# A change to a kernel

A Trainium2 kernel in Tile. Each change is traced through the code before it is run; then its result is given, and at the end why.

## The inputs

From the reference program:

~~~python
D_MODEL = 1024
BATCH = 1
SEQ = 1024
DEPTH = 1
CHUNK = 64
HEAD_DIM = 64
M_HEADS = 4
R_HEADS = 6
W_HEADS = 6
M_WIDTH = M_HEADS * HEAD_DIM
R_WIDTH = R_HEADS * HEAD_DIM
W_WIDTH = W_HEADS * HEAD_DIM
MIX_WIDTH = M_WIDTH + R_WIDTH + W_WIDTH
CONV_WIDTH = 4
W_LORA = 64
A_LORA = 64
G_LORA = 128
D_FF = -(-8 * D_MODEL // (3 * 256)) * 256
M_COLS = 4 * M_WIDTH + 2 * M_HEADS
R_COLS = 4 * R_WIDTH
W_COLS = 3 * W_WIDTH + W_LORA + A_LORA + G_LORA
P_COLS = M_COLS + R_COLS + W_COLS
RMS_EPS = 1e-6
HEAD_LN_EPS = 1e-5
RWKV_LN_EPS = 64e-5
ROPE_BASE = 10000.0
M_INIT = -1e30
kernel_name = "hybrid_mlstm_retention_rwkv7_trunk"
_first_inputs = setup_inputs
_narrow_inputs = setup_inputs
~~~

The reference program's inputs, by name, type and shape:

~~~text
x: float32 [1, 1024, 1024]
w_in: float32 [1, 1024, 3976]
ln1_g: float32 [1, 1024]
ln2_g: float32 [1, 1024]
lnf_g: float32 [1024]
m_conv: float32 [1, 4, 512]
m_b_i: float32 [1, 4]
m_b_f: float32 [1, 4]
m_ln_g: float32 [1, 256]
rw_mu: float32 [1, 1408]
rw_w0: float32 [1, 384]
rw_w_up: float32 [1, 64, 384]
rw_a0: float32 [1, 384]
rw_a_up: float32 [1, 64, 384]
rw_g_up: float32 [1, 128, 384]
rw_k_k: float32 [1, 384]
rw_k_a: float32 [1, 384]
rw_r_k: float32 [1, 384]
rw_ln_g: float32 [1, 384]
rw_ln_b: float32 [1, 384]
w_out: float32 [1, 1024, 1024]
w_gate: float32 [1, 1024, 2816]
w_up: float32 [1, 1024, 2816]
w_down: float32 [1, 2816, 1024]
~~~

## The kernel

This version passes the check below. Parts that the changes do not touch are left out, as marked.

~~~python
import math
from contextlib import ExitStack
import numpy as np
import concourse.bass as bass
import concourse.tile as tile
from concourse import mybir
from concourse._compat import with_exitstack
F32 = mybir.dt.float32
F32R = mybir.dt.float32r
AF = mybir.ActivationFunctionType
ALU = mybir.AluOpType
AX = mybir.AxisListType
PSUM = bass.MemoryType.PSUM
DRAM = bass.MemoryType.DRAM
P = 128
T = 1024
D = 1024
HF = 512
KT = 8
DH = 64
NC64 = 16
D_FF = 2816
FT = D_FF // P
EDEC = math.exp(-0.5)
M_INIT = -1e30
RMS_EPS = 1e-6
VEC = {}
_n = 0
for _name, _w in (
    ("ln1_g", 8), ("ln2_g", 8), ("lnf_g", 8), ("mu", 11), ("w0", 3), ("a0", 3), ("k_k", 3), ("k_a", 3),
    ("r_k", 3), ("ln_g", 3), ("ln_b", 3), ("m_ln_g", 2), ("conv", 16), ("b_i", 1), ("b_f", 1),
):
    VEC[_name] = (_n, _n + _w)
    _n += _w
NVEC = _n
CST = {}
_n = 0
for _name, _w in (
    ("ident", 128), ("bones", 128), ("ind", 2), ("mask_k", 64), ("mask_r", 64), ("reset", 256), ("causal", 128), ("tri", 128),
    ("qdec", 6), ("kdec", 6), ("cdec", 3), ("eps", 16),
):
    CST[_name] = (_n, _n + _w)
    _n += _w
NCST = _n
@with_exitstack
def trunk_kernel(ctx: ExitStack, tc: tile.TileContext, a: dict, out: bass.AP):
    nc = tc.nc
    V, S, G, PE, SY = nc.vector, nc.scalar, nc.gpsimd, nc.tensor, nc.sync
    const = ctx.enter_context(tc.tile_pool(name="const", bufs=1))
    act = ctx.enter_context(tc.tile_pool(name="act", bufs=4))
    dram = ctx.enter_context(tc.tile_pool(name="dram", bufs=1, space=DRAM))
    wp = ctx.enter_context(tc.tile_pool(name="wp", bufs=2))
    ev = ctx.enter_context(tc.tile_pool(name="ev", bufs=4))
    ps_a = ctx.enter_context(tc.tile_pool(name="ps_a", bufs=2, space=PSUM))
    ps_m = ctx.enter_context(tc.tile_pool(name="ps_m", bufs=2, space=PSUM))
    ps_c = ctx.enter_context(tc.tile_pool(name="ps_c", bufs=2, space=PSUM))
    ps_t = ctx.enter_context(tc.tile_pool(name="ps_t", bufs=2, space=PSUM))
    def acc_tile():
        return ps_a.tile([P, HF], F32, name="acc", tag="acc")
    def misc_tile():
        return ps_m.tile([P, HF], F32, name="misc", tag="misc")
    def chain_tile():
        return ps_c.tile([P, HF], F32, name="chain", tag="chain")
    def att_tile():
        return ps_t.tile([P, HF], F32, name="att", tag="att")
    vec = const.tile([P, NVEC], F32, name="vec")
    SY.dma_start(out=vec, in_=a["vec"])
    def vc(name, i=0):
        lo = VEC[name][0] + i
        return vec[:, lo:lo + 1]
    def cc(name):
        lo, hi = CST[name]
        return cst[:, lo:hi]
    def split_hi(hi, src, scale=1.0):
        S.activation(hi, src, AF.Copy, scale=scale)
    def split_lo(lo, src, hi, eng=None):
        (eng or V).tensor_tensor(lo, src, hi.bitcast(F32), ALU.subtract)
    def w_raw(src):
        raw = wp.tile([P, KT, P], F32, name="wraw", tag="wraw")
        SY.dma_start(out=raw, in_=src)
        return raw
    def w_split(raw, eng=None):
        hi = wp.tile([P, 1056], F32R, name="whi", tag="whi")[:, 0:1024].rearrange("p (k c) -> p k c", k=KT)
        lo = wp.tile([P, 1056], F32R, name="wlo", tag="wlo")[:, 0:1024].rearrange("p (k c) -> p k c", k=KT)
        for ks in (slice(0, 4), slice(4, 8)):
            split_hi(hi[:, ks], raw[:, ks])
            split_lo(lo[:, ks], raw[:, ks], hi[:, ks], eng)
        return hi, lo
    def load_w(src, eng=None):
        return w_split(w_raw(src), eng)
    def three(ps, hi, lo, xh, xl):
        for k in range(KT):
            PE.matmul(ps, lhsT=hi[:, k, :], rhs=xh[:, k, :], start=(k == 0), stop=False)
            PE.matmul(ps, lhsT=hi[:, k, :], rhs=xl[:, k, :], start=False, stop=False)
            PE.matmul(ps, lhsT=lo[:, k, :], rhs=xh[:, k, :], start=False, stop=(k == KT - 1))
    def rms_stats(pool, acc, ntt, tag, dst):
        ps = misc_tile()
        for t in range(ntt):
            PE.matmul(ps[:, t:t + 1], lhsT=acc[:, t * P:(t + 1) * P], rhs=ones1, start=True, stop=True)
        ms = pool.tile([P, KT], F32, name="ms", tag=f"ms{tag}")
        V.tensor_scalar(ms[:, :ntt], ps[:, :ntt], 1.0 / D, RMS_EPS, ALU.mult, ALU.add)
        G.tensor_tensor(dst[:, :ntt], ms[:, :ntt], neghalf[:, :ntt], ALU.pow)
    def rms_expand(ps, rstd, t0, n):
        for t in range(n):
            PE.matmul(ps[:, t * P:(t + 1) * P], lhsT=rstd[:, t0 + t:t0 + t + 1].broadcast_to([P, P]),
                      rhs=ident, start=True, stop=True)
    two = (0, 1)
    y_dram = [dram.tile([HF, D], F32, name=f"y_dram{h}", tag=f"y_dram{h}") for h in two]
    gate_dram = [dram.tile([KT, P, HF], F32, name=f"gate_dram{h}", tag=f"gate_dram{h}") for h in two]
    add_dram = [dram.tile([3, P, HF], F32, name=f"add_dram{h}", tag=f"add_dram{h}") for h in two]
    mqk_dram = [dram.tile([4, P, HF], F32, name=f"mqk_dram{h}", tag=f"mqk_dram{h}") for h in two]
    rqk_dram = [dram.tile([6, P, HF], F32, name=f"rqk_dram{h}", tag=f"rqk_dram{h}") for h in two]
    v_dram = [dram.tile([HF, 640], F32, name=f"v_dram{h}", tag=f"v_dram{h}") for h in two]
    GT = const.tile([P, 2, KT, 4], F32, name="GT")
    rstd = const.tile([P, KT], F32, name="rstd_x")
    rdec = const.tile([P, KT, 6], F32, name="rdec")
    RS = const.tile([P, T], F32, name="RS")
    def rows_of(q):
        return slice(q * 64, (q + 1) * 64)
    ph1 = ctx.enter_context(ExitStack())
    sb = ph1.enter_context(tc.tile_pool(name="sb", bufs=1, reuse_waits="tile"))
    at = ph1.enter_context(tc.tile_pool(name="at", bufs=1, reuse_waits="tile"))
    NT = 11
    def tmp(shape=None, name="t"):
        t = sb.tile([P, 520], F32, name=name, tag="t", bufs=NT)
        if shape is None:
            return t[:, 0:HF]
        n = int(np.prod(shape[1:]))
        v = t[:shape[0], 0:n]
        if len(shape) == 3:
            v = v.rearrange("p (a b) -> p a b", b=shape[2])
        return v
    def etmp(n=HF, name="e"):
        return ev.tile([P, 520], F32, name=name, tag="ev")[:, 0:n]
    xh = [act.tile([P, KT, HF], F32R, name="act", tag="act") for _ in two]
    xl = [act.tile([P, KT, HF], F32R, name="act", tag="act") for _ in two]
    raw0 = w_raw(a["w_cm"][0])
    sqa = [tmp(name="sqa") for _ in two]
    cst = const.tile([P, NCST], F32, name="cst")
    for h in range(2):
        sl = slice(h * HF, (h + 1) * HF)
        for k in range(KT):
            xt = etmp(name="xt")
            SY.dma_start(out=xt, in_=a["xT"][:, k, sl])
            S.activation(xh[h][:, k, :], xt, AF.Copy, scale=vc("ln1_g", k))
            V.scalar_tensor_tensor(xl[h][:, k, :], in0=xt, scalar=vc("ln1_g", k),
                                   in1=xh[h][:, k, :].bitcast(F32), op0=ALU.mult, op1=ALU.subtract)
            if k == 0:
                S.activation(sqa[h], xt, AF.Square)
            else:
                sq = tmp(name="sq")
                S.activation(sq, xt, AF.Square)
                G.tensor_tensor(sqa[h], sqa[h], sq, ALU.add)
        if h == 0:
            first_w = w_split(raw0)
            SY.dma_start(out=cst, in_=a["cst"])
    ident = cc("ident")
    neghalf = const.tile([P, 16], F32, name="neghalf")
    G.memset(neghalf, -0.5)
    ones1 = const.tile([P, 1], F32, name="ones1")
    G.memset(ones1, 1.0)
    omu = const.tile([P, 11], F32, name="omu")
    V.tensor_scalar(omu, vec[:, VEC["mu"][0]:VEC["mu"][1]], -1.0, 1.0, ALU.mult, ALU.add)
    hka = const.tile([P, 3], F32, name="hka")
    V.tensor_scalar(hka, vec[:, VEC["k_a"][0]:VEC["k_a"][1]], 0.5, None, ALU.mult)
    oka = const.tile([P, 3], F32, name="oka")
    V.tensor_scalar(oka, vec[:, VEC["k_a"][0]:VEC["k_a"][1]], -0.5, 1.0, ALU.mult, ALU.add)
    hw0 = const.tile([P, 3], F32, name="hw0")
    V.tensor_scalar(hw0, vec[:, VEC["w0"][0]:VEC["w0"][1]], 0.5, None, ALU.mult)
    ha0 = const.tile([P, 3], F32, name="ha0")
    V.tensor_scalar(ha0, vec[:, VEC["a0"][0]:VEC["a0"][1]], 0.5, None, ALU.mult)
    up = sb.tile([P, 384], F32, name="up", tag="up")
    SY.dma_start(out=up, in_=a["wa_up"])
    for h in range(2):
        rms_stats(sb, sqa[h], 4, "a", rstd[:, 4 * h:4 * h + 4])
        ps = misc_tile()
        rms_expand(ps, rstd, 4 * h, 4)
        S.copy(out=RS[:, h * HF:(h + 1) * HF], in_=ps)
    G.tensor_tensor(rdec, rstd.unsqueeze(2).broadcast_to([P, KT, 6]), cc("kdec").unsqueeze(1).broadcast_to([P, KT, 6]),
                    ALU.mult)
    def proj(idx):
        hi, lo = first_w if idx == 0 else load_w(a["w_cm"][idx], G)
        for h in range(2):
            ps = acc_tile()
            three(ps, hi, lo, xh[h], xl[h])
            yield h, ps
    def evict(ps, h, dst):
        V.tensor_tensor(dst, ps, RS[:, h * HF:(h + 1) * HF], ALU.mult)
    def shift_mix(idx, alloc_p, alloc_m):
        carry = sb.tile([P, 1], F32, name="carry", tag="carry", bufs=2)
        for h, ps in proj(idx):
            p = alloc_p()
            if h == 0:
                G.memset(p[:, 0:1], 0.0)
            else:
                G.tensor_copy(p[:, 0:1], carry)
            evict(ps, h, p[:, 1:HF + 1])
            if h == 0:
                G.tensor_copy(carry, p[:, HF:HF + 1])
            m = alloc_m()
            S.activation(m, p[:, 1:HF + 1], AF.Copy, scale=omu[:, idx:idx + 1])
            V.scalar_tensor_tensor(m, in0=p[:, 0:HF], scalar=vc("mu", idx), in1=m, op0=ALU.mult, op1=ALU.add)
            yield h, m
    wa = []
    for h, m in shift_mix(0, lambda: tmp((P, HF + 1), "rp"), lambda: sb.tile([P, HF], F32, name="wa", tag="wa", bufs=2)):
# ... lines 206 to 208 left out
    def rwkv_half(i, h, r, k, v):
        ch = slice(i * P, (i + 1) * P)
        pa = misc_tile()
        PE.matmul(pa, lhsT=up[64:128, ch], rhs=wa[h][64:128, :], start=True, stop=True)
        th = tmp(name="th")
        S.activation(th, pa, AF.Tanh, scale=0.5, bias=ha0[:, i:i + 1])
        kk = tmp(name="kk")
        S.activation(kk, k, AF.Copy, scale=vc("k_k", i))
        t1 = tmp(name="t1")
        S.activation(t1, kk, AF.Square)
        pn = misc_tile()
        for t in range(4):
            PE.matmul(pn[:, 2 * t:2 * t + 2], lhsT=t1[:, t * P:(t + 1) * P], rhs=cc("ind"), start=True, stop=True)
        rn = sb.tile([P, 8], F32, name="rn", tag="rn", bufs=2)
        V.tensor_scalar(rn, pn[:, 0:8], 1e-24, None, ALU.max)
        G.tensor_tensor(rn, rn, neghalf[:, 0:8], ALU.pow)
        S.activation(t1, th, AF.Identity, scale=hka[:, i:i + 1], bias=oka[:, i:i + 1])
        V.tensor_tensor(k, k, t1, ALU.mult)
        V.scalar_tensor_tensor(t1, in0=r, scalar=vc("r_k", i), in1=k, op0=ALU.mult, op1=ALU.mult)
        pw = misc_tile()
        PE.matmul(pw, lhsT=up[0:64, ch], rhs=wa[h][0:64, :], start=True, stop=True)
        cs = tmp(name="cs")
        S.activation(cs, pw, AF.Tanh, scale=0.5, bias=hw0[:, i:i + 1])
        V.tensor_scalar(cs, cs, 0.5, 0.5, ALU.mult, ALU.add)
        for z in (slice(0, 256), slice(256, 512)):
            V.tensor_tensor_scan(cs[:, z], data0=cc("reset"), data1=cs[:, z], initial=0.0, op0=ALU.mult, op1=ALU.add)
        er = tmp((P, 8, 65), "er")
        G.memset(er[:, :, 0:1], 1.0)
        S.activation(er[:, :, 1:65], c3(cs), AF.Exp, scale=-EDEC)
        ek = cs
        S.activation(ek, cs, AF.Exp, scale=EDEC)
        pe = misc_tile()
        for t in range(4):
            for q in range(2):
                PE.matmul(pe[rows_of(q), t * P:(t + 1) * P],
                          lhsT=rn[:, 2 * t + q:2 * t + q + 1].broadcast_to([P, 64]), rhs=ident,
                          start=True, stop=True)
        V.tensor_tensor(kk, kk, pe, ALU.mult)
        V.tensor_scalar(th, th, -0.5, -0.5, ALU.mult, ALU.add)
        V.tensor_tensor(th, th, kk, ALU.mult)
        E = sb.tile([P, 8, 2, 256], F32, name="E", tag="E", bufs=2)
        kb = sb.tile([P, 8, 2, 64], F32, name="kb", tag="kb")
# ... lines 251 to 256 left out
        for q in range(2):
            rows, orow = rows_of(q), rows_of(1 - q)
            for c0 in range(0, 8, 4):
                pgm = misc_tile()
                g4 = pgm.rearrange("p (c x) -> p c x", c=4)
                for c in range(4):
                    PE.matmul(g4[:, c, :], lhsT=kb[rows, c0 + c, :, :].rearrange("p a t -> p (a t)"),
                              rhs=E[rows, c0 + c, q, 128:256], start=True, stop=True)
                cs4 = slice(c0, c0 + 4)
                msk = cc("mask_k").unsqueeze(1).broadcast_to([P, 4, 64])
                V.tensor_tensor(E[orow, cs4, q, 192:256], g4[rows, :, 0:64], msk[rows], ALU.mult)
                V.tensor_tensor(E[orow, cs4, q, 128:192], g4[orow, :, 0:64], msk[orow], ALU.mult)
                V.tensor_tensor(E[:, cs4, q, 64:128], g4[:, :, 64:128],
                                cc("mask_r").unsqueeze(1).broadcast_to([P, 4, 64]), ALU.mult)
        dl = sb.tile([P, 8], F32, name="dl", tag="dl", bufs=3)
        G.tensor_copy(dl, er[:, :, 64])
        inv = rwkv_inverse_issue(i, h, E)
        V.tensor_tensor(kb, kb, er[:, :, 64:65].unsqueeze(3).broadcast_to([P, 8, 2, 64]), ALU.mult)
        for c0 in range(0, 8, 4):
            pt = misc_tile()
            for c in range(4):
                PE.transpose(out=pt[:, c * P:(c + 1) * P], in_=kb[:, c0 + c, :, :].rearrange("p a t -> p (a t)"),
                             identity=ident)
            S.copy(out=E[:, c0:c0 + 4, :, 0:64], in_=pt.rearrange("p (c q d) -> p c q d", c=4, q=2))
        X = sb.tile([P, 8, 2, 64], F32, name="X", tag="X", bufs=2)
        pt = misc_tile()
        for t in range(4):
            PE.transpose(out=pt[:, t * P:(t + 1) * P], in_=v[:, t * P:(t + 1) * P], identity=ident)
        p4 = pt.rearrange("p (t q d) -> p t q d", t=4, q=2)
        S.copy(out=X[64:128, 1::2, 0, :], in_=p4[64:128, :, 0, :])
        S.copy(out=X[0:64, 0::2, 1, :], in_=p4[0:64, :, 1, :])
        V.tensor_copy(X[64:128, 0::2, 0, :], p4[0:64, :, 0, :])
        V.tensor_copy(X[0:64, 1::2, 1, :], p4[64:128, :, 1, :])
        pb = misc_tile()
        PE.matmul(pb, lhsT=cc("bones"), rhs=t1, start=True, stop=True)
        V.tensor_tensor(t1, pb, v, ALU.mult)
        S.activation(t1, t1, AF.Identity, bias=vc("ln_b", i))
        SY.dma_start(out=add_dram[h][i], in_=t1)
        rwkv_inverse(i, h, E, inv)
        return dict(E=E, X=X, dl=dl)
    blk = lambda q, b: slice((1 - q) * 64 + b * 32, (1 - q) * 64 + b * 32 + 32)
    col = lambda b: slice(192 + b * 32, 224 + b * 32)
    def rwkv_inverse_issue(i, h, E):
        ab_d = dram.tile([2, 2, 8, 32, 32], F32, name="ab_d", tag=f"ab_d{i}{h}")
        for q in range(2):
            for b in range(2):
                SY.dma_start(out=ab_d[b, q].rearrange("c s t -> s c t"), in_=E[blk(q, b), :, q, col(b)])
        MN = sb.tile([64, 32, 32], F32, name="MN", tag="MN")
        R = tmp((64, 16, 32), "R")
        for g in range(2):
            SY.dma_start(out=MN[32 * g:32 * g + 32], in_=ab_d.rearrange("b q c s t -> (b q c) s t"))
        return MN, R
    def rwkv_inverse(i, h, E, inv):
        MN, R = inv
        rt = sb.tile([64, 128], F32, name="rtmp", tag="rtmp")
        for g in range(2):
            G.tensor_copy(R[32 * g:32 * g + 32], MN[32 * g:32 * g + 32, g::2, :])
        for u in range(1, 31):
            n, w = (u + 1) // 2, 31 - u
            tv = rt[:, 0:n * w].rearrange("p (s t) -> p s t", t=w)
            V.tensor_tensor(tv, R[:, 0:n, u:u + 1].broadcast_to([64, n, w]),
                            MN[:, u:u + 1, u + 1:32].broadcast_to([64, n, w]), ALU.mult)
            V.tensor_tensor(R[:, 0:n, u + 1:32], R[:, 0:n, u + 1:32], tv, ALU.add)
        r_d = dram.tile([2, 2, 8, 32, 32], F32, name="r_d", tag=f"r_d{i}{h}")
        rf = R.rearrange("p s t -> p (s t)")
        for g in range(2):
            G.memset(rf[32 * g:32 * g + 32, g::34], 1.0)
            SY.dma_start(out=r_d.rearrange("b q c (j g) t -> g (b q c) j t", g=2)[g], in_=R[32 * g:32 * g + 32])
        T11, Q = (tmp(name="tq")[:, z:z + 256].rearrange("p (c t) -> p c t", c=8) for z in (0, 256))
        pq, pr = misc_tile(), misc_tile()
        q3, r3 = (z.rearrange("p (c t) -> p c t", c=16) for z in (pq, pr))
        for q in range(2):
            for b in range(2):
                SY.dma_start(out=E[blk(q, b), :, q, col(b)], in_=r_d[b, q].rearrange("c s t -> s c t"))
            V.transpose(out=T11[blk(q, 0)], in_=E[blk(q, 0), :, q, col(0)])
        for c in range(8):
            for q in range(2):
                PE.matmul(q3[blk(q, 1), c, :], lhsT=E[blk(q, 0), c, q, col(1)], rhs=T11[blk(q, 0), c, :],
                          start=True, stop=True)
        for q in range(2):
            S.copy(out=Q[blk(q, 1)], in_=q3[blk(q, 1), 0:8])
        for c in range(8):
            for q in range(2):
                PE.matmul(r3[blk(q, 0), c, :], lhsT=Q[blk(q, 1), c, :], rhs=E[blk(q, 1), c, q, col(1)],
                          start=True, stop=True)
        for q in range(2):
            S.copy(out=E[blk(q, 0), :, q, col(1)], in_=r3[blk(q, 0), 0:8])
    def rwkv_chain(i, hv):
        st = None
        for h in range(2):
            E, X, dl = (hv[h][n] for n in ("E", "X", "dl"))
            yw = tmp((P, 8, 64), "yw")
            for c in range(8):
                first, last = h == 0 and c == 0, h == 1 and c == 7
                if first:
                    st = sb.tile([P, 64], F32, name="st", tag="st", bufs=2)
                    G.memset(st, 0.0)
                    for q in range(2):
                        G.memset(X[rows_of(q), 0, q, :], 0.0)
                chn = chain_tile()
                pm = sb.tile([P, 64], F32, name="pm", tag="pm", bufs=2)
                for q in range(2):
                    PE.matmul(chn[rows_of(1 - q), 0:64], lhsT=E[:, c, q, 128:192], rhs=X[:, c, q, :],
                              start=True, stop=True)
                V.tensor_copy(pm, chn[:, 0:64])
                for q in range(2):
                    PE.matmul(chn[rows_of(q), 64:128], lhsT=E[rows_of(1 - q), c, q, 192:256], rhs=pm[rows_of(1 - q), :],
                              start=True, stop=True)
                S.copy(out=X[0:64, c, 0, :], in_=chn[0:64, 64:128])
                V.tensor_copy(X[64:128, c, 1, :], chn[64:128, 64:128])
                for q in range(2):
                    if not last:
                        PE.matmul(chn[rows_of(q), 128:192], lhsT=E[:, c, q, 0:64], rhs=X[:, c, q, :], start=True, stop=True)
                if not last:
                    nX, n = (X, c + 1) if c < 7 else (hv[1]["X"], 0)
                    nst = sb.tile([P, 64], F32, name="st", tag="st", bufs=2)
                    for q in range(2):
                        d = rows_of(q)
                        V.scalar_tensor_tensor(nX[d, n, q, :], in0=st[d, :], scalar=dl[d, c:c + 1],
                                               in1=chn[d, 128:192], op0=ALU.mult, op1=ALU.add)
                        G.tensor_copy(nst[d, :], nX[d, n, q, :])
                for q in range(2):
                    d, o = rows_of(q), rows_of(1 - q)
                    PE.matmul(chn[o, 192:256], lhsT=E[:, c, q, 64:128], rhs=X[:, c, q, :], start=True, stop=False)
                    PE.matmul(chn[o, 192:256], lhsT=E[d, c, q, 192:256], rhs=st[d, :], start=False, stop=True)
                S.copy(out=yw[:, c, :], in_=chn[:, 192:256])
                if not last:
                    st = nst
            for q in range(2):
                cl = 640 + (2 * i + q) * 64
                SY.dma_start(out=y_dram[h][:, cl:cl + 64].rearrange("(c t) d -> t c d", t=64), in_=yw[rows_of(1 - q)])
    def rwkv_pair(i):
        rkv = [[m for _, m in shift_mix(j + i, lambda: tmp((P, HF + 1), "rp"), tmp)] for j in (2, 5, 8)]
        rwkv_chain(i, [rwkv_half(i, h, *(z[h] for z in rkv)) for h in range(2)])
    def rwkv_gate():
        gup = at.tile([P, 384], F32, name="gup", tag="ak")
        SY.dma_start(out=gup, in_=a["g_up"])
        for h, s in shift_mix(1, lambda: etmp(HF + 1, "gp"), lambda: etmp(name="sgl")):
            S.activation(s, s, AF.Tanh, scale=0.5)
            V.tensor_scalar(s, s, 0.5, 0.5, ALU.mult, ALU.add)
            for i in range(3):
                pg = att_tile()
                PE.matmul(pg, lhsT=gup[:, i * P:(i + 1) * P], rhs=s, start=True, stop=True)
                g = etmp(name="g")
                S.copy(out=g, in_=pg)
                SY.dma_start(out=gate_dram[h][5 + i], in_=g)
    def mlstm_proj(j):
        prev = None
        for h, ps in proj(11 + j):
# ... lines 406 to 411 left out
            cv = etmp(name="cv")
            S.activation(cv, p[:, 3:HF + 3], AF.Copy, scale=vc("conv", 4 * j + 3))
            for w in range(3):
                V.scalar_tensor_tensor(cv, in0=p[:, w:w + HF], scalar=vc("conv", 4 * j + w), in1=cv,
                                       op0=ALU.mult, op1=ALU.add)
            th = etmp(name="mth")
# ... lines 418 to 422 left out
    def v_proj(g):
        n, c0 = ((264, 0), (256, 264), (128, 520))[g]
        his, los = [], []
        for k0 in (0, 4):
            raw = wp.tile([P, 4, n], F32, name="vraw", tag="wraw")
            SY.dma_start(out=raw, in_=a["w_tm"][:, k0:k0 + 4, c0:c0 + n])
            hi = wp.tile([P, 1056], F32R, name="vhi", tag="whi")[:, 0:4 * n].rearrange("p (k c) -> p k c", k=4)
            lo = wp.tile([P, 1056], F32R, name="vlo", tag="wlo")[:, 0:4 * n].rearrange("p (k c) -> p k c", k=4)
# ... lines 431 to 434 left out
        for t in range(KT):
# ... lines 436 to 447 left out
            else:
                nh, h0 = n // 64, 4 * (g - 1)
                V.tensor_tensor(vt.rearrange("p (h d) -> p h d", d=64), o.rearrange("p (h d) -> p h d", d=64),
                                rdec[:, t, h0:h0 + nh].unsqueeze(2).broadcast_to([P, nh, 64]), ALU.mult)
                SY.dma_start(out=v_dram[h][ts, 256 * g:256 * g + n], in_=vt)
    def ret_proj(j):
        for h, ps in proj(15 + j):
            x = etmp(name="rx")
            evict(ps, h, x)
            SY.dma_start(out=rqk_dram[h][j], in_=x)
    def gate_proj(j):
        for h, ps in proj(21 + j):
            x = etmp(name="gx")
            evict(ps, h, x)
            th = etmp(name="gth")
            S.activation(th, x, AF.Tanh, scale=0.5)
            V.tensor_scalar(th, th, 0.5, 0.5, ALU.mult, ALU.add)
            if j < 2:
                V.tensor_scalar(th, th, vc("m_ln_g", j), None, ALU.mult)
            else:
                V.tensor_tensor(th, th, x, ALU.mult)
            SY.dma_start(out=gate_dram[h][j], in_=th)
    mg = {}
    def aq_tile(name):
        return at.tile([P, 768], F32, name=name, tag="aq", bufs=2)
    def aw_tile(name):
        return at.tile([P, 768], F32, name=name, tag="aw", bufs=2)
    def av_tile(name):
        return at.tile([P, 384], F32, name=name, tag="av", bufs=2)
    def mlstm_gates():
        lanes = aq_tile("gl")[0:32].rearrange("p (n t) -> p n t", n=6)
        ones, gi, gf, t0, t1, gg = (lanes[:, n] for n in range(6))
        G.memset(ones, 1.0)
        pt = att_tile()
        for w in range(2):
            PE.transpose(out=pt[0:32, w * P:(w + 1) * P], in_=GT[:, w].rearrange("p c h -> p (c h)"), identity=ident)
        V.tensor_scalar(gi, pt[0:32, 0:P], vc("b_i")[0:32], None, ALU.add)
        V.tensor_scalar(gf, pt[0:32, P:2 * P], vc("b_f")[0:32], None, ALU.add)
        V.scalar_tensor_tensor(t0, in0=gf, scalar=-1.0, in1=gf, op0=ALU.mult, op1=ALU.min)
        S.activation(t0, t0, AF.Exp)
        S.activation(t0, t0, AF.Ln, bias=1.0)
        V.scalar_tensor_tensor(t0, in0=gf, scalar=0.0, in1=t0, op0=ALU.min, op1=ALU.subtract)
        V.tensor_tensor_scan(gf, data0=ones, data1=t0, initial=0.0, op0=ALU.mult, op1=ALU.add)
        V.tensor_tensor(gg, gi, gf, ALU.subtract)
        V.tensor_tensor_scan(t1, data0=ones, data1=gg, initial=M_INIT, op0=ALU.mult, op1=ALU.max)
        bl_d = dram.tile([2, 32], F32, name="bl_d", tag="bl_d")
        SY.dma_start(out=bl_d[0].unsqueeze(1), in_=t1[:, P - 1:P])
        SY.dma_start(out=bl_d[1].unsqueeze(1), in_=gf[:, P - 1:P])
        m2 = at.tile([4, 2, 8], F32, name="m2", tag="m2")
        for w in range(2):
            SY.dma_start(out=m2[:, w], in_=bl_d[w].rearrange("(c h) -> h c", h=4))
        mp = at.tile([4, 9], F32, name="mp4", tag="mp4")
        G.memset(mp[:, 0:1], M_INIT)
        V.tensor_tensor_scan(mp[:, 1:9], data0=m2[:, 0], data1=m2[:, 1], initial=M_INIT, op0=ALU.max, op1=ALU.add)
        mp_d = dram.tile([32], F32, name="mp_d", tag="mp_d")
        SY.dma_start(out=mp_d.rearrange("(c h) -> h c", h=4), in_=mp[:, 0:8])
        mpl = at.tile([32, 1], F32, name="mpl", tag="mpl")
        SY.dma_start(out=mpl, in_=mp_d.unsqueeze(1))
        V.tensor_scalar(t1, t1, mpl, None, ALU.max)
        ng = at.tile([32, 1], F32, name="ngl", tag="ngl")
        V.tensor_scalar(ng, t1[:, P - 1:P], -1.0, None, ALU.mult)
        g_d = dram.tile([32, P], F32, name="g_d", tag="g_d")
        SY.dma_start(out=g_d, in_=t1)
        V.tensor_tensor(gf, gf, t1, ALU.add)
        S.activation(gf, gf, AF.Exp, scale=-1.0)
        S.activation(gi, t1, AF.Exp, scale=-1.0, bias=mpl)
        S.activation(t0, gg, AF.Exp, bias=ng)
        V.tensor_scalar(t0, t0, 0.125, None, ALU.mult)
        dec = at.tile([32, 1], F32, name="dec", tag="dec")
        S.activation(dec, mpl, AF.Exp, bias=ng)
        d_d = dram.tile([32], F32, name="d_d", tag="d_d")
        SY.dma_start(out=d_d.unsqueeze(1), in_=dec)
        decr = at.tile([P, 8, 2], F32, name="decr", tag="decr")
        dv = d_d.rearrange("(c p q) -> q c p", q=2, p=2)
        for q in range(2):
            SY.dma_start(out=decr[rows_of(q)], in_=dv[q].unsqueeze(0).broadcast_to([64, 8, 2]))
        tok = at.tile([P, 4, 8, 4], F32, name="gtok", tag="gtok")
        pt = att_tile()
        for w, z in enumerate((gg, gf, gi, t0)):
            PE.transpose(out=pt[:, w * 32:(w + 1) * 32], in_=z, identity=ident[0:32, 0:32])
        S.copy(out=tok, in_=pt[:, 0:P].rearrange("p (w c h) -> p w c h", w=4, c=8))
        mg.update(g_d=g_d, decr=decr, gs=tok[:, 0], emr=tok[:, 1], iw=tok[:, 2], sw=tok[:, 3])
    CS, RR = {}, {}
    def chunk_of(c):
        return c // 4, slice((c % 4) * P, (c % 4) * P + P)
    def mlstm_chunk(c):
        h2, sl = chunk_of(c)
        mq = aq_tile("mq")[:, 0:512].rearrange("p (k t) -> p k t", k=4)
        SY.dma_start(out=mq, in_=mqk_dram[h2][:, :, sl].rearrange("k p t -> p k t"))
        MV = av_tile("MV")[:, 0:260].rearrange("p (h d) -> p h d", h=4)
        G.memset(MV[:, :, 64:65], 1.0)
        SY.dma_start(out=MV[:, :, 0:64], in_=v_dram[h2][sl, 0:256].rearrange("p (h d) -> p h d", d=64))
        w = aw_tile("grep")[:, 0:512].rearrange("p (h t) -> p h t", h=4)
        SY.dma_start(out=w, in_=mg["g_d"][4 * c:4 * c + 4, :].unsqueeze(0).broadcast_to([P, 4, P]))
        G.tensor_tensor(w, w, cc("causal").unsqueeze(1).broadcast_to([P, 4, P]), ALU.add)
        for h in range(4):
            S.activation(w[:, h, :], w[:, h, :], AF.Exp, scale=-1.0, bias=mg["gs"][:, c, h:h + 1])
        hh = at.tile([P, 4, 65], F32, name="hh", tag="hh")
        y = at.tile([P, 4, 64], F32, name="my", tag="ay", bufs=1)
        for q in range(2):
            rows = rows_of(q)
            pss = att_tile()
            for p in range(2):
                PE.matmul(pss[:, p * P:(p + 1) * P], lhsT=mq[rows, 2 + p, :], rhs=mq[rows, p, :], start=True, stop=True)
            wq = w[:, q::2, :]
            V.scalar_tensor_tensor(wq, in0=pss[:, 0:256].rearrange("p (a b) -> p a b", a=2), scalar=0.125, in1=wq,
                                   op0=ALU.mult, op1=ALU.mult)
            po = att_tile()
            p4 = po[:, 0:260].rearrange("p (w a e) -> p w a e", w=2, a=2)
            for p in range(2):
                PE.matmul(p4[:, 0, p, :], lhsT=w[:, 2 * p + q, :], rhs=MV[:, 2 * p + q, :], start=True, stop=True)
                if c:
                    PE.matmul(p4[:, 1, p, :], lhsT=mq[rows, p, :], rhs=CS["t"][rows, p, :], start=True, stop=True)
            dst = hh[:, q::2, :]
            if c:
                V.tensor_tensor(dst, p4[:, 1], mg["iw"][:, c, q::2].unsqueeze(2).broadcast_to([P, 2, 65]), ALU.mult)
                V.tensor_tensor(dst, dst, p4[:, 0], ALU.add)
            else:
                V.tensor_copy(dst, p4[:, 0])
        dn = at.tile([P, 4], F32, name="dn", tag="dn", bufs=2)
        V.scalar_tensor_tensor(dn, in0=hh[:, :, 64], scalar=-1.0, in1=hh[:, :, 64], op0=ALU.mult, op1=ALU.max)
        V.tensor_tensor(dn, dn, mg["emr"][:, c, :], ALU.max)
        V.reciprocal(dn, dn)
        V.tensor_tensor(y, hh[:, :, 0:64], dn.unsqueeze(2).broadcast_to([P, 4, 64]), ALU.mult)
        SY.dma_start(out=y_dram[h2][sl, 0:256], in_=y.rearrange("p h d -> p (h d)"))
        if c == KT - 1:
            return
        pk = att_tile()
        for p in range(2):
            PE.transpose(out=pk[:, p * P:(p + 1) * P], in_=mq[:, 2 + p, :], identity=ident)
        ks = at.tile([P, 384], F32, name="mks", tag="ak")[:, 0:256].rearrange("p (h d) -> p h d", d=64)
        V.tensor_tensor(ks, pk[:, 0:256].rearrange("p (h d) -> p h d", d=64),
                        mg["sw"][:, c, :].unsqueeze(2).broadcast_to([P, 4, 64]), ALU.mult)
        pc = att_tile()
        p3 = pc[:, 0:130].rearrange("p (a e) -> p a e", a=2)
        for p in range(2):
            for q in range(2):
                PE.matmul(p3[rows_of(q), p, :], lhsT=ks[:, 2 * p + q, :], rhs=MV[:, 2 * p + q, :], start=True, stop=True)
        nw = at.tile([P, 2, 65], F32, name="CS", tag="CS", bufs=2)
        if c == 0:
# ... lines 588 to 593 left out
    def ret_chunk(c):
        h2, sl = chunk_of(c)
        rq = aq_tile("rq")[:, 0:768].rearrange("p (k t) -> p k t", k=6)
        rs = aw_tile("rs")[:, 0:768].rearrange("p (k t) -> p k t", k=6)
        rot = at.tile([P, 2, P], F32, name="rot", tag="rot")
        SY.dma_start(out=rot, in_=a["rot"][:, :, c * P:(c + 1) * P])
        src = rqk_dram[h2][:, :, sl].rearrange("k p t -> p k t")
        SY.dma_start(out=rq, in_=src)
        for b in range(4):
            SY.dma_start(out=rs[b * 32:(b + 1) * 32], in_=src[(b ^ 1) * 32:(b ^ 1) * 32 + 32])
        RV = av_tile("RV")
        SY.dma_start(out=RV, in_=v_dram[h2][sl, 256:640])
        G.tensor_tensor(rs, rs, rot[:, 1:2, :].broadcast_to([P, 6, P]), ALU.mult)
        V.tensor_tensor(rq, rq, rot[:, 0:1, :].broadcast_to([P, 6, P]), ALU.mult)
        V.tensor_tensor(rq, rq, rs, ALU.add)
        sw = aw_tile("rsw")[:, 0:768].rearrange("p (q a t) -> p q a t", q=2, a=3)
        y = at.tile([P, 6, 64], F32, name="ry", tag="ay", bufs=1)
        for q in range(2):
            rows = rows_of(q)
            pss = att_tile()
            for p in range(3):
                PE.matmul(pss[:, p * P:(p + 1) * P], lhsT=rq[rows, 3 + p, :], rhs=rq[rows, p, :], start=True, stop=True)
            V.tensor_tensor(sw[:, q], pss[:, 0:384].rearrange("p (a j) -> p a j", a=3),
                            cc("tri").unsqueeze(1).broadcast_to([P, 3, P]), ALU.mult)
            po = att_tile()
            p3 = po[:, 0:192].rearrange("p (a e) -> p a e", a=3)
            for p in range(3):
                hd = 2 * p + q
                PE.matmul(p3[:, p, :], lhsT=sw[:, q, p, :], rhs=RV[:, hd * 64:hd * 64 + 64], start=True, stop=(c == 0))
                if c:
                    PE.matmul(p3[:, p, :], lhsT=rq[rows, p, :], rhs=RR["t"][rows, p, :], start=False, stop=True)
            V.tensor_tensor(y[:, q::2, :], p3, cc("qdec")[:, q::2].unsqueeze(2).broadcast_to([P, 3, 64]), ALU.mult)
        SY.dma_start(out=y_dram[h2][sl, 256:640], in_=y.rearrange("p h d -> p (h d)"))
        if c == KT - 1:
            return
        pk = att_tile()
        for p in range(3):
            PE.transpose(out=pk[:, p * P:(p + 1) * P], in_=rq[:, 3 + p, :], identity=ident)
        ks = at.tile([P, 384], F32, name="rks", tag="ak")
        S.copy(out=ks, in_=pk[:, 0:384])
        pr = att_tile()
        p3 = pr[:, 0:192].rearrange("p (a e) -> p a e", a=3)
        for p in range(3):
            for q in range(2):
                hd = slice((2 * p + q) * 64, (2 * p + q) * 64 + 64)
                PE.matmul(p3[rows_of(q), p, :], lhsT=ks[:, hd], rhs=RV[:, hd], start=True, stop=True)
        nw = at.tile([P, 3, 64], F32, name="RR", tag="RR", bufs=2)
        if c:
            V.tensor_tensor(nw, p3, RR["t"], ALU.add)
            G.tensor_tensor(nw, nw, cc("cdec").unsqueeze(2).broadcast_to([P, 3, 64]), ALU.mult)
        else:
            V.tensor_tensor(nw, p3, cc("cdec").unsqueeze(2).broadcast_to([P, 3, 64]), ALU.mult)
        RR["t"] = nw
    def head_norms(t, yh, yl):
        h2, sl = chunk_of(t)
        add = av_tile("add").rearrange("p (k t) -> p k t", k=3)
        SY.dma_start(out=add, in_=add_dram[h2][:, :, sl].rearrange("k p t -> p k t"))
        for j in range(2):
            y = tmp((P, 8, 64), "y")
            SY.dma_start(out=y, in_=y_dram[h2][sl, j * HF:(j + 1) * HF].rearrange("p (h d) -> p h d", d=64))
            gate = etmp(name="gate").rearrange("p (k t) -> p k t", k=4)
            SY.dma_start(out=gate, in_=gate_dram[h2][4 * j:4 * j + 4, :, sl].rearrange("k p t -> p k t"))
            mean = at.tile([P, 8], F32, name="mean", tag="mean", bufs=2)
            V.tensor_reduce(mean, y, AX.X, ALU.add)
            V.tensor_scalar(mean, mean, 1.0 / 64, None, ALU.mult)
            V.tensor_tensor(y, y, mean.unsqueeze(2).broadcast_to([P, 8, 64]), ALU.subtract)
            sq = tmp((P, 8, 64), "ysq")
            S.activation(sq, y, AF.Square)
            var = at.tile([P, 8], F32, name="var", tag="var", bufs=2)
            V.tensor_reduce(var, sq, AX.X, ALU.add)
            V.scalar_tensor_tensor(var, in0=var, scalar=1.0 / 64, in1=cc("eps")[:, 8 * j:8 * j + 8], op0=ALU.mult, op1=ALU.add)
            G.tensor_tensor(var, var, neghalf[:, 0:8], ALU.pow)
            V.tensor_tensor(y, y, var.unsqueeze(2).broadcast_to([P, 8, 64]), ALU.mult)
            pt = att_tile()
            for k in range(4):
                PE.transpose(out=pt[:, k * P:(k + 1) * P], in_=y[:, 2 * k:2 * k + 2, :].rearrange("p a d -> p (a d)"), identity=ident)
            p3 = pt.rearrange("p (k t) -> p k t", k=4)
            yt = tmp((P, 4, P), "yt")
            if j == 0:
                V.tensor_tensor(yt, p3, gate, ALU.mult)
            else:
                V.tensor_tensor(yt[:, 0, :], p3[:, 0], gate[:, 0, :], ALU.mult)
                for i in range(3):
                    V.scalar_tensor_tensor(yt[:, 1 + i, :], in0=p3[:, 1 + i], scalar=vc("ln_g", i), in1=add[:, i, :],
                                           op0=ALU.mult, op1=ALU.add)
                G.tensor_tensor(yt[:, 1:4, :], yt[:, 1:4, :], gate[:, 1:4, :], ALU.mult)
            ks = slice(4 * j, 4 * j + 4)
            split_hi(yh[:, ks, sl], yt)
            split_lo(yl[:, ks, sl], yt, yh[:, ks, sl])
    rwkv_pair(0)
    v_proj(0)
# ... lines 685 to 703 left out
    for h in range(2):
        yT.append([act.tile([P, KT, HF], F32R, name="act", tag="act") for _ in two])
# ... lines 706 to 709 left out
    x2p = ctx.enter_context(tc.tile_pool(name="x2p", bufs=1, reuse_waits="tile"))
    x2 = [x2p.tile([P, KT, HF], F32, name=f"x2_{h}", tag=f"x2_{h}") for h in range(2)]
    with ExitStack() as ph2b:
        sb = ph2b.enter_context(tc.tile_pool(name="sb2b", bufs=1, reuse_waits="tile"))
        for h in range(2):
# ... lines 715 to 721 left out
            sqa = sb.tile([P, HF], F32, name="sqa2", tag="sqa2")
            for k in range(KT):
                if k == 0:
                    S.activation(sqa, x2[h][:, k, :], AF.Square)
                else:
                    sq = sb.tile([P, HF], F32, name="sq2", tag="sq2", bufs=2)
                    S.activation(sq, x2[h][:, k, :], AF.Square)
                    V.tensor_tensor(sqa, sqa, sq, ALU.add)
            rs = sb.tile([P, 4], F32, name="rsb", tag="rsb")
            rms_stats(sb, sqa, 4, "b", rs)
            pr = misc_tile()
            rms_expand(pr, rs, 0, 4)
            hh_ = act.tile([P, KT, HF], F32R, name="act", tag="act")
            hl_ = act.tile([P, KT, HF], F32R, name="act", tag="act")
            for k in range(KT):
                t = sb.tile([P, HF], F32, name="h2t", tag="sq2", bufs=2)
                V.scalar_tensor_tensor(t, in0=x2[h][:, k, :], scalar=vc("ln2_g", k), in1=pr, op0=ALU.mult, op1=ALU.mult)
                split_hi(hh_[:, k, :], t)
                split_lo(hl_[:, k, :], t, hh_[:, k, :])
            h2h.append(hh_)
            h2l.append(hl_)
    with ExitStack() as ph3:
        sb = ph3.enter_context(tc.tile_pool(name="sb3", bufs=2, reuse_waits="tile"))
        GRP = 2
        for f0 in range(0, FT, GRP):
            ah, al, dh, dl = [], [], [], []
            for f in range(f0, f0 + GRP):
                wg = load_w(a["w_gate"][f])
                wu = load_w(a["w_up"][f])
                a_h = sb.tile([P, 2, HF], F32R, name="a_h", tag="a_h", bufs=4)
                a_l = sb.tile([P, 2, HF], F32R, name="a_l", tag="a_l", bufs=4)
# ... lines 753 to 764 left out
                d_h = sb.tile([P, KT, P], F32R, name="d_h", tag="d_h", bufs=3)
                d_l = sb.tile([P, KT, P], F32R, name="d_l", tag="d_l", bufs=3)
# ... lines 767 to 778 left out
        for h in range(2):
            sqa = sb.tile([P, HF], F32, name="sqa3", tag="sqa3", bufs=1)
# ... lines 781 to 787 left out
            rs = sb.tile([P, 4], F32, name="rsc", tag="rsc")
# ... lines 789 to 798 left out
    def put(name, val):
        lo, hi = CST[name]
        c[:, lo:hi] = np.asarray(val, f).reshape(P, hi - lo)
# ... lines 802 to 819 left out
    rot = np.stack([np.concatenate([cos] * 4), np.concatenate([-sin, sin, -sin, sin])], axis=1)
    return c, np.ascontiguousarray(rot, f)
def _layout(inp):
# ... lines 823 to 826 left out
    def tiles(cols):
        return w[:, cols].reshape(KT, P, -1).transpose(1, 0, 2)
# ... lines 829 to 845 left out
    def put(name, val):
        lo, hi = VEC[name]
        vec[:, lo:hi] = val
# ... lines 849 to 858 left out
    vec[0:32, VEC["b_i"][0]] = np.tile(g["m_b_i"][0], 8)
    vec[0:32, VEC["b_f"][0]] = np.tile(g["m_b_f"][0], 8)
# ... lines 861 to 863 left out
def kernel(**inputs):
# ... lines 865 to 869 left out
    for name, v in ar.items():
        arrays[f"in_{name}"] = v
        aps[name] = nc.dram_tensor(f"in_{name}", v.shape, mybir.dt.from_np(v.dtype), kind="ExternalInput").ap()
    o = nc.dram_tensor("out_T", (D, T), F32, kind="ExternalOutput").ap()
# ... lines 874 to 878 left out
~~~

## The check

Each version is built for the chip and then run in the instruction-level simulator with its race detector on. The run must end, and the outputs must be finite and agree with the reference within bounds. A version can fail by a data race, a semaphore race, a deadlock, NaN or inf, wrong values, a read of memory that it has not written, or a refusal by the build. The simulator fills memory that was never written with NaN and refuses most reads of bytes that still belong to an earlier tile. Tile gives a tile its slot at its first write; tiles of one tag take their slots in the order in which the code first writes them, while other ready work may be reordered; a deadlock over slots is found when the kernel is built.

## Change 1, to the kernel above

~~~diff
--- before.py
+++ after.py
@@ -120,7 +120,7 @@
     ph1 = ctx.enter_context(ExitStack())
     sb = ph1.enter_context(tc.tile_pool(name="sb", bufs=1, reuse_waits="tile"))
     at = ph1.enter_context(tc.tile_pool(name="at", bufs=1, reuse_waits="tile"))
-    NT = 11
+    NT = 10
     def tmp(shape=None, name="t"):
         t = sb.tile([P, 520], F32, name=name, tag="t", bufs=NT)
         if shape is None:
@@ -292,8 +292,7 @@
         V.tensor_tensor(t1, pb, v, ALU.mult)
         S.activation(t1, t1, AF.Identity, bias=vc("ln_b", i))
         SY.dma_start(out=add_dram[h][i], in_=t1)
-        rwkv_inverse(i, h, E, inv)
-        return dict(E=E, X=X, dl=dl)
+        return dict(E=E, X=X, dl=dl, inv=inv)
     blk = lambda q, b: slice((1 - q) * 64 + b * 32, (1 - q) * 64 + b * 32 + 32)
     col = lambda b: slice(192 + b * 32, 224 + b * 32)
     def rwkv_inverse_issue(i, h, E):
@@ -301,8 +300,8 @@
         for q in range(2):
             for b in range(2):
                 SY.dma_start(out=ab_d[b, q].rearrange("c s t -> s c t"), in_=E[blk(q, b), :, q, col(b)])
-        MN = sb.tile([64, 32, 32], F32, name="MN", tag="MN")
-        R = tmp((64, 16, 32), "R")
+        MN = sb.tile([64, 32, 32], F32, name="MN", tag="MN", bufs=1)
+        R = sb.tile([64, 16, 32], F32, name="R", tag="inv", bufs=2)
         for g in range(2):
             SY.dma_start(out=MN[32 * g:32 * g + 32], in_=ab_d.rearrange("b q c s t -> (b q c) s t"))
         return MN, R
@@ -322,7 +321,8 @@
         for g in range(2):
             G.memset(rf[32 * g:32 * g + 32, g::34], 1.0)
             SY.dma_start(out=r_d.rearrange("b q c (j g) t -> g (b q c) j t", g=2)[g], in_=R[32 * g:32 * g + 32])
-        T11, Q = (tmp(name="tq")[:, z:z + 256].rearrange("p (c t) -> p c t", c=8) for z in (0, 256))
+        tq = sb.tile([P, HF], F32, name="tq", tag="inv", bufs=2)
+        T11, Q = (tq[:, z:z + 256].rearrange("p (c t) -> p c t", c=8) for z in (0, 256))
         pq, pr = misc_tile(), misc_tile()
         q3, r3 = (z.rearrange("p (c t) -> p c t", c=16) for z in (pq, pr))
         for q in range(2):
@@ -345,7 +345,7 @@
         st = None
         for h in range(2):
             E, X, dl = (hv[h][n] for n in ("E", "X", "dl"))
-            yw = tmp((P, 8, 64), "yw")
+            yw = sb.tile([P, 8, 64], F32, name="yw", tag="inv", bufs=2)
             for c in range(8):
                 first, last = h == 0 and c == 0, h == 1 and c == 7
                 if first:
@@ -387,7 +387,10 @@
                 SY.dma_start(out=y_dram[h][:, cl:cl + 64].rearrange("(c t) d -> t c d", t=64), in_=yw[rows_of(1 - q)])
     def rwkv_pair(i):
         rkv = [[m for _, m in shift_mix(j + i, lambda: tmp((P, HF + 1), "rp"), tmp)] for j in (2, 5, 8)]
-        rwkv_chain(i, [rwkv_half(i, h, *(z[h] for z in rkv)) for h in range(2)])
+        hv = [rwkv_half(i, h, *(z[h] for z in rkv)) for h in range(2)]
+        for h in range(2):
+            rwkv_inverse(i, h, hv[h]["E"], hv[h]["inv"])
+        rwkv_chain(i, hv)
     def rwkv_gate():
         gup = at.tile([P, 384], F32, name="gup", tag="ak")
         SY.dma_start(out=gup, in_=a["g_up"])
@@ -542,8 +545,8 @@
         G.tensor_tensor(w, w, cc("causal").unsqueeze(1).broadcast_to([P, 4, P]), ALU.add)
         for h in range(4):
             S.activation(w[:, h, :], w[:, h, :], AF.Exp, scale=-1.0, bias=mg["gs"][:, c, h:h + 1])
-        hh = at.tile([P, 4, 65], F32, name="hh", tag="hh")
-        y = at.tile([P, 4, 64], F32, name="my", tag="ay", bufs=1)
+        hh = at.tile([P, 384], F32, name="hh", tag="ay")[:, 0:260].rearrange("p (h d) -> p h d", h=4)
+        y = hh[:, :, 0:64]
         for q in range(2):
             rows = rows_of(q)
             pss = att_tile()
@@ -568,8 +571,8 @@
         V.scalar_tensor_tensor(dn, in0=hh[:, :, 64], scalar=-1.0, in1=hh[:, :, 64], op0=ALU.mult, op1=ALU.max)
         V.tensor_tensor(dn, dn, mg["emr"][:, c, :], ALU.max)
         V.reciprocal(dn, dn)
-        V.tensor_tensor(y, hh[:, :, 0:64], dn.unsqueeze(2).broadcast_to([P, 4, 64]), ALU.mult)
-        SY.dma_start(out=y_dram[h2][sl, 0:256], in_=y.rearrange("p h d -> p (h d)"))
+        V.tensor_tensor(y, y, dn.unsqueeze(2).broadcast_to([P, 4, 64]), ALU.mult)
+        SY.dma_start(out=y_dram[h2][sl, 0:256].rearrange("p (h d) -> p h d", d=64), in_=y)
         if c == KT - 1:
             return
         pk = att_tile()
@@ -607,7 +610,7 @@
         V.tensor_tensor(rq, rq, rot[:, 0:1, :].broadcast_to([P, 6, P]), ALU.mult)
         V.tensor_tensor(rq, rq, rs, ALU.add)
         sw = aw_tile("rsw")[:, 0:768].rearrange("p (q a t) -> p q a t", q=2, a=3)
-        y = at.tile([P, 6, 64], F32, name="ry", tag="ay", bufs=1)
+        y = at.tile([P, 6, 64], F32, name="ry", tag="ay")
         for q in range(2):
             rows = rows_of(q)
             pss = att_tile()
~~~

### Trace

1. The hunks in order.
 - `NT = 11` becomes 10: tag "t" loses one [P,520] fp32 slot.
 - `rwkv_half` no longer calls `rwkv_inverse`; it returns `inv` in the dict.
 - `rwkv_inverse_issue`: MN keeps tag "MN" with one slot; R moves from "t" to a new tag "inv" with two slots.
 - `rwkv_inverse`: tq moves from "t" to "inv"; T11 and Q are its halves.
 - `rwkv_chain`: yw moves from "t" to "inv".
 - `rwkv_pair`: both halves run first, then both inverses, then the chain.
 - `mlstm_chunk`: hh becomes a view of a tile of tag "ay"; y is hh's columns 0:64; the separate "my" tile and tag "hh" go.
 - `mlstm_chunk`: the final multiply works in place, and the DMA takes a 3-D pattern.
 - `ret_chunk`: `bufs=1` is dropped on "ay", and the pool default is 1.

2. Tag "t" first, on pair 0. `rkv` runs `shift_mix` three times, with `lambda: tmp((P, HF + 1), "rp")` and `tmp`. Each run makes, for h=0 and h=1, one rp and one m. rp dies once m is formed and its carry copied. The m tiles stay: r0, r1, k0, k1, v0, v1, which is 6 slots held. At the last trip (j=8, h=1) five m tiles, one rp and the new m need 7 of 10, so this part fits. The wa tiles use tag "wa" and do not count.

3. `rwkv_half(0, 0, ...)` then first-writes tag "t" in this order: th (Tanh of pa), kk (Copy of k), t1 (Square of kk), cs (Tanh of pw), er (`G.memset(er[:, :, 0:1], 1.0)`). With the six m tiles, th, kk, t1 and cs fill slots 7 to 10. er is an eleventh tile. With `NT = 11` it had a slot, which agrees with the passing code; with 10 it must wait for a release. Question: can any of the ten be released before er is written?

4. Each holder is taken in turn.
 - cs: `S.activation(er[:, :, 1:65], c3(cs), AF.Exp, scale=-EDEC)` reads it into er, so its release follows er's writes.
 - kk: `V.tensor_tensor(kk, kk, pe, ALU.mult)` follows, with pe a misc tile that needs only rn and ident. Then `V.tensor_tensor(th, th, kk, ALU.mult)` reads kk. These could be done without er.
 - th: its product with kk still has to be consumed, and the only place before `kb` and E are read is the unprinted block that fills them.
 - r0: its last printed use is t1's product; k0: t1's product as well.
 - v0: read by the transposes into X and by `V.tensor_tensor(t1, pb, v, ALU.mult)`.
 - r1, k1, v1: read only in the second half.

5. The lines filling E and kb are partly left out. The printed reads bound what they contain: the matmul takes `kb[rows, c0 + c, :, :]`, two 64-column groups, against `E[rows, c0 + c, q, 128:256]`, two more. No printed line writes these first. The inputs prepared for them are likely th, kk, k, r, er and ek. The output columns 64:128 go through `mask_r`, so one E group carries r, and `ek = cs` is made after er's Exp has read cs. So r0, k0, th and kk are held by products with er or ek. ek overwrites cs in place, so it waits for er's Exp, and er's Exp waits for er's slot. These four releases are thus behind er; this part leans on the data flow, since the lines themselves are not printed.

6. t1 looks like an escape: its later accesses, `PE.matmul(pb, lhsT=cc("bones"), rhs=t1, ...)`, the product with v, the bias and the DMA to `add_dram`, use no er. Could the scheduler run them early? pb is a tile of tag "misc". First writes within that tag follow code order: pa, pn, pw, pe, four pgm, then the transposes, then pb. The pgm matmuls read E and kb, hence er and ek. pb therefore comes after er, and t1 cannot be freed first.

7. v0 goes the same way: its transposes write a pt tile of tag "misc" that follows the pgm tiles, and its last read also needs pb. r1, k1 and v1 need the second half, whose pa follows pb in "misc" and whose th follows er in "t". All ten holders therefore wait on er, and er waits on one of them. Reordering does not help, since no ready instruction frees a slot. The cycle closes on the first call of `rwkv_half`.

8. MN: does its single slot also close a cycle now? The second half's `SY.dma_start(out=MN[...])` waits for MN of h=0, whose last read is the u=30 product in `rwkv_inverse(0)`, later in code. That work needs MN0, R0, rtmp and the G copies. It uses no data from MN1, and the r_d DMAs come after the loop. Other ready work may pass the waiting DMA, so no data cycle shows here.

9. Tag "inv": R is first written in `rwkv_inverse` by `G.tensor_copy(R[...], MN[...])`, so first writes run R0, tq0, R1, tq1, yw0, yw1. R1 takes R0's slot after the r_d DMAs read R0; tq1 follows tq0's last read by the r3 matmuls; the yw tiles follow R1 and tq1. Each predecessor finishes without its successor.

10. `mlstm_chunk`: y aliases hh's columns 0:64. dn reads column 64, which the in-place multiply does not write, and dn is finished first because the multiply reads it. The view has shape [P,4,65] in 260 of 384 columns, and dst is written for q=0 and q=1 over all four heads. The DMA's two patterns are both [128,4,64]. "ay" at one slot alternates between hh and ry, each freed by its DMA.

11. Space: minus 2080 for "t", plus 4096 for "inv", minus 1040 for "hh", with "ay" still 1536: about 1 KiB more per partition. The total cannot be formed from the printed lines, and the growth is small.

12. Weighing: the er slot cycle sits in the first pair, on every schedule, and is met at the build before anything runs. MN, "inv" and "ay" hold. What is left open is the unprinted fill of E and kb: an early last use of r0 or k0 there would free a slot, but the masks and operands argue against it. The forecast is a deadlock over the slots of tag "t".

Verdict before the run: it deadlocks (chance of passing: 5 in 100).

### Result

The version deadlocked.

~~~text
DeadlockException: Deadlock detected!
Tile MV_4263 (needed by I-4264, InstMemset from kernel.py::541) is waiting for a slot of tag 'av' of pool 'at' (bufs=2); all of that tag's slots are held by MV_4162, MV_4209.
Tile rot_5482 (needed by I-5483, InstDMACopy from kernel.py::602) is waiting for a slot of tag 'rot' (without tag= or offset=, a tile's tag is its name) of pool 'at' (bufs=1); all of that tag's slots are held by rot_5430.
Tile er_582 (needed by I-583, InstMemset from kernel.py::236) is waiting for a slot of tag 't' of pool 'sb' (bufs=10); all of that tag's slots are held by cs_577, kk_560, t1_562, t_378, t_409, t_450, t_481, t_522, t_553, th_558.
Tile acc_1776 (needed by I-1777, InstMatmult from kernel.py::93) is waiting for a slot of tag 'acc' (without tag= or offset=, a tile's tag is its name) of pool 'ps_a' (bufs=2); all of that tag's slots are held by acc_1704, acc_1736.
Tile whi_2724 (needed by I-2726, InstActivation from kernel.py::75) is waiting for a slot of tag 'whi' (without tag= or offset=, a tile's tag is its name) of pool 'wp' (bufs=2); all of that tag's slots are held by whi_1770, whi_1842.
Tile wraw_2890 (needed by I-2891, InstDMACopy from kernel.py::80) is waiting for a slot of tag 'wraw' (without tag= or offset=, a tile's tag is its name) of pool 'wp' (bufs=2); all of that tag's slots are held by wraw_2722, wraw_2806.
If the tiles on a line above must be live at the same time, raise bufs= for their tag or give some of them another tag.
  line 877, in kernel: with tile.TileContext(nc) as tc:
~~~

## Trying a fix

Steps 3 to 7 found this fault. The message confirms it: `er_582` waits at line 236 for tag "t" (`bufs=10`), held by six `t` tiles, `th_558`, `kk_560`, `t1_562` and `cs_577`. Moving `cs` to "inv", vacant during the halves, keeps `NT = 10` and adds no slot.

~~~diff
--- before.py
+++ after.py
@@ -228,5 +228,5 @@
         pw = misc_tile()
         PE.matmul(pw, lhsT=up[0:64, ch], rhs=wa[h][0:64, :], start=True, stop=True)
-        cs = tmp(name="cs")
+        cs = sb.tile([P, HF], F32, name="cs", tag="inv", bufs=2)
         S.activation(cs, pw, AF.Tanh, scale=0.5, bias=hw0[:, i:i + 1])
         V.tensor_scalar(cs, cs, 0.5, 0.5, ALU.mult, ALU.add)
~~~

Six m tiles, th, kk, t1 and er make exactly 10. Tag "inv" is now first written as cs0, cs1, R0, tq0, R1, tq1, yw0, yw1; both cs tiles are likely released in the unprinted fills, without any inverse. A 2048-byte cs leaves the slot size alone, whereas an eleventh "t" slot would add 2080 bytes. Open risks are the already tight SBUF total and MN's single slot across the deferred inverses. Chance of passing: 80 in 100.

The patched version passed the check.

The pass confirms that the slot cycle at `er` is gone, and that the nine remaining tiles with `er` fit ten slots. It does not prove any hunk alone, and the patched version was not run on a chip. "Vacant during the halves" holds for the first pair only: a later pair's `cs` must wait for a `yw` of an earlier one. Until that release the later `cs` cannot run beside the earlier pair's chain; every hunk of the change stays.

## Why change 1 failed

Tiles of one tag are first written in code order, a rule from the check's text. It ties `t1` to `pb`, which follows the transposes of kb in tag "misc"; these read kb after the printed product with `er[:, :, 64:65]`, so the tie to er needs no left-out line. The late `pb` also stands in the first kernel, where `NT = 11` left er a slot.

On a chip. The build stops while the instructions are being ordered, so no program exists and nothing reaches a chip.

The trace in hindsight. Steps 3 and 6 decided it and hold: the count leaves er without a slot, and only the place of `pb` in the order of tag "misc" kept `t1`, whose remaining work reads nothing made from er. Step 7 adds the same for `v0`.

Step 5 rested on left-out lines, the fill of E and kb. The deadlock settles the doubt that step 12 left open: no early last use of `r0` or `k0` freed a slot in time.

Steps 8 to 10, on MN, "inv" and "ay", agree with the message, which names none of those tags, and with the patched version, which keeps those changes. There each pair's two `cs` tiles come before the order that step 9 gives for "inv". The space sum of step 11, 976 bytes of growth by the tile shapes, raised no refusal there. One detail of step 10 does not hold: `hh` and `ry` do not alternate in "ay" throughout. `MV_4162`, `MV_4209` and `MV_4263` stand 47 and 54 numbers apart, which the instructions and tiles of `mlstm_chunk` fill, so no `ret_chunk` comes between them. Each tile is still freed by its DMA.

To carry over. When a change lowers `bufs` of a shared tag, adds a tile to it or lengthens a tile's life in it, count the tiles of that tag live at each first write, and for each holder find its last use, read or write; a use that goes through another tag's tile is also tied to the code order of that tag's first writes.
